# A change to a kernel

A Trainium2 kernel in raw Bass. Each change is traced through the code before it is run; then its result is given, and at the end why.

## The inputs

From the reference program:

~~~python
D_MODEL = 1024
BATCH = 1
SEQ = 2048
DEPTH = 1
D_MIX = D_MODEL
HEAD_DIM = 64
W_A = D_MIX // 4
W_B = D_MIX // 4
W_C = D_MIX - W_A - W_B
N_HEADS_A = W_A // HEAD_DIM
N_Q_HEADS = W_C // HEAD_DIM
GQA_GROUP = 4
N_KV_HEADS = N_Q_HEADS // GQA_GROUP
KV_W = N_KV_HEADS * HEAD_DIM
CHUNK = 128
CONV_WIDTH = 31
CONV_PAD = CONV_WIDTH // 2
WINDOW = 128
BLOCK = 128
N_BUCKETS = 32
MAX_DISTANCE = 128
LN_EPS = 1e-5
NEG_INF = -1e30
DEEPNORM_ALPHA = (2 * DEPTH) ** 0.25
DEEPNORM_BETA = (8 * DEPTH) ** -0.25
SPLITS = (W_A, W_A, W_A,
          W_B, W_B, W_B,
          W_C, KV_W, KV_W, W_C)
D_IN = 3 * W_A + 3 * W_B + 2 * W_C + 2 * KV_W
ATTN_WIDTH = 3 * D_MODEL // 4
N_ATTN_HEADS = ATTN_WIDTH // HEAD_DIM
CONV_WIDTH_2 = D_MODEL - ATTN_WIDTH
MIX_WIDTH = ATTN_WIDTH + CONV_WIDTH_2
IN_WIDTH = 4 * ATTN_WIDTH + 4 * CONV_WIDTH_2
CONV_K = 3
DILATED_PATTERNS = ((128, 1), (512, 4), (2048, 16))
ROPE_THETA = 10000.0
NORM_EPS = 1e-6
_drawn_inputs = setup_inputs
def setup_inputs(seed=0):
    out = dict(first_inputs(seed))
    for name, value in second_inputs(seed + 1).items():
        if name != "x":
            out[name + "_2"] = value
    return out
def setup_inputs(seed=0):
    import zlib
    import numpy as np
    out = dict(_drawn_inputs(seed))
    spreads = {}
    factors = {'gmlp_ln_g': 7.308,
     'gmlp_ln_b': 8.0,
     'b_spatial': 3.601,
     'conv_b': 8.0,
     'conv_ln_g': 6.17,
     'conv_ln_b': 8.0,
     'attn_sink': 64.0,
     'rel_bias': 3.238,
     'norm_pre_g_2': 3.735,
     'norm_post_g_2': 46.444}
    for name, (base, spread) in spreads.items():
        noise = np.random.default_rng([zlib.crc32(name.encode()), seed]).standard_normal(out[name].shape)
        drawn = base * np.exp(spread * noise) if base else spread * noise
        out[name] = __import__('jax').numpy.asarray(drawn.astype(out[name].dtype))
    for name, factor in factors.items():
        out[name] = (out[name] * factor).astype(out[name].dtype)
    return out
~~~

## The kernel

This version passes the check below. Parts that the changes do not touch are left out, as marked.

~~~python
import itertools
import concourse.bass as bass
from concourse import mybir
F32 = mybir.dt.float32
FR = mybir.dt.float32r
FH = mybir.dt.float16
BF = mybir.dt.bfloat16
ALU = mybir.AluOpType
ACT = mybir.ActivationFunctionType
S, D = 2048, 1024
NT = S // 128
NEG = -1e30
LN_EPS = 1e-5
RMS_EPS = 1e-6
DEEPNORM = 2 ** 0.25
PATTERNS = (1, 4, 16)
# ... lines 17 to 22 stand in the diff
        self.h, self.n, self.base = h, 0, 0
    def up(self, by=1):
        self.n += by
        return self.h, by
    def at(self, k):
        return self, (self.base + k if k > 0 else 0)
    def now(self):
        return self, self.n
# ... lines 31 to 33 left out
    def wait_ge(self, sem, value):
        if self.seen.get(sem, 0) < value:
            self.seen[sem] = value
            self.e.wait_ge(sem.h, value)
def two_block_program(nc, A, out, ctx, stack):
    pe, act, dve, pool, sp = (Engine(e) for e in (nc.tensor, nc.scalar, nc.vector, nc.gpsimd, nc.sync))
# ... lines 40 to 43 left out
    def sem(name):
        if name not in named:
            kind = kind_of(name)
            old = spare.get(kind)
            named[name] = old.pop() if old else Sem(ctx.enter_context(nc.semaphore(f"{name}_{next(serial)}")))
            named[name].base = named[name].n
        return named[name]
    def sems(name, n):
        return [sem(f"{name}{i}") for i in range(n)]
# ... lines 53 to 64 left out
        for eng in (act, dve, pool, sp):
            for s, n in new:
                eng.wait_ge(s, n)
    def scratch(name, shape, dt=F32):
        return nc.dram_tensor("scr_" + name, shape, dt, kind="Internal").ap()
    def f(ap):
        return ap.bitcast(F32)
    def sb(name, shape, dt=F32, scope=ctx):
        return scope.enter_context(nc.sbuf_tensor(name, shape, dt))
    def sbs(name, n, shape, dt=F32, scope=ctx):
        return [sb(f"{name}{i}", shape, dt, scope) for i in range(n)]
# ... lines 76 to 80 left out
        def take(self, freed):
            b = self.ids[self.n % len(self.ids)]
            self.n += 1
            before, bank_free[b] = bank_free[b], freed
            return banks[b], before
    ident = sb("ident", [128, 128])
# ... lines 87 to 93 left out
    cw2 = sb("cw2", [128, 2, 3])
    power = sb("power", [128, 16])
# ... lines 96 to 101 stand in the diff
    def sp_first_constants():
        for dst, src in ((ident[:], A["c_ident"]), (gT[:], A["ln_in_g"].rearrange("(t p) -> p t", p=128)),
                         (bT[:], A["ln_in_b"].rearrange("(t p) -> p t", p=128))):
            nc.sync.dma_start(dst, src, allow_slow_non_contiguous=True).then_inc(*c_first.up(16))
    def sp_other_constants():
        pairs = [(sink[:], A["attn_sink"].partition_broadcast(128).rearrange("p a h -> p (a h)")),
# ... lines 108 to 113 left out
        for dst, src in pairs:
# ... lines 115 to 117 left out
        ins = None
# ... lines 119 to 184 left out
    def norm_stage(tag, scope, src, gain, shift, gain_ready, x_ready, late, xh, xl, keep, wts, outs, heads, ones):
        begin()
        handed_over = hand_over() if late else ()
        x_in, v_out, h_out, l_out = sems("nx", 4), sems("vo", 2), sems("sh", 2), sems("sl", 2)
# ... lines 189 to 191 left out
        g_pw, g_one, g_bd = sem("g_pw"), sem("g_one"), sem("g_bd")
        d_bd, d_vs = sem("d_bd"), sem("d_vs")
        vt, vh = heads
        splits = [wts.chunks[n]["kind"][0] == "f" for n in range(3)]
# ... lines 196 to 202 stand in the diff
        if turned:
            vf = sbs(f"{tag}vf", 2, [128, 512], F32, scope)
# ... lines 205 to 213 left out
        work = [("load", 0)]
# ... lines 215 to 230 left out
        bk = Banks(range(8))
        turn_bank, v_bank, steps, n_mm, n_split, n_val = {}, {}, {}, 0, 0, 0
        for item in work:
# ... lines 234 to 373 left out
        def dve_bound(n):
            cols = slice(128, 256) if wts.chunks[n]["kind"] == "fv" else slice(0, 256)
            nc.vector.tensor_reduce(wmax[:, n, :], wts.raw[:, :, cols], mybir.AxisListType.X, ALU.max, apply_absolute_value=True).then_inc(*d_bd.up())
            dve.wait_ge(*d_bd.now())
            nc.vector.tensor_tensor(wmax[:, n, :], wmax[:, n, :], most[:, 0, :], ALU.mult).then_inc(*d_bd.up())
            dve.wait_ge(*d_bd.now())
            nc.vector.tensor_reduce(bound[:, n, 0:1], wmax[:, n, :], mybir.AxisListType.X, ALU.add).then_inc(*d_bd.up())
        def pool_bound(n):
            k = valued.index(n)
            pool.wait_ge(*d_bd.at(n_most + 3 * k + 3))
            nc.gpsimd.partition_all_reduce(bound[:, n, 1:2], bound[:, n, 0:1], 128, bass.bass_isa.ReduceOp.add).then_inc(*g_bd.up())
        def dve_fit(n):
            k = valued.index(n)
            dve.wait_ge(*g_bd.at(k + 1))
            nc.vector.tensor_scalar(bound[:, n, 0:1], bound[:, n, 1:2], 1e-30, VTOP, ALU.max, ALU.mult).then_inc(*d_vs.up())
            dve.wait_ge(*d_vs.now())
            nc.vector.reciprocal(fit[:, n:n + 1], bound[:, n, 0:1]).then_inc(*d_vs.up())
            at = 1 + n if ones else 0
            nc.vector.tensor_scalar(vback[:, at:at + 1], bound[:, n, 0:1], 0.5 if ones else 0.5 / PSCALE, None, ALU.mult).then_inc(*d_vs.up())
            dve.wait_ge(*d_vs.now())
# ... lines 394 to 419 left out
                            nc.vector.scalar_tensor_tensor(lbuf[(e - 1) % 2][:], bank[:], wts.chunks[n]["scale"], f(hbuf[(e - 1) % 2][:]),
                                                           ALU.mult, ALU.subtract).then_inc(*d_kl.up())
# ... lines 422 to 495 left out
        work, taps, n_bias, n_conv, n_ug = [], [], 0, -1, -1
# ... lines 497 to 517 left out
        bk, plan = Banks(range(6)), {}
# ... lines 519 to 522 left out
        for at, item in enumerate(work):
# ... lines 524 to 715 left out
        rows = {n: sb("row" + n, [128, 256], scope=scope) for n in ("ag", "ab", "cg", "cb")}
        work, open_ = [], [["ws", 0, 0]]
# ... lines 718 to 739 left out
        taken, used = {}, {}
        for kind, i, step in (x for x in work if x[0] in ("sp", "cb")):
# ... lines 742 to 746 left out
        bk, plan, n_mm, t_n, t_free = Banks(range(8)), {}, 0, 0, [(p_mm, 0)] * 2
        for at, item in enumerate(work):
# ... lines 749 to 841 left out
                    nc.vector.scalar_tensor_tensor(fbuf[i % 2][:], tbuf[t][:], 1.0, plan["bank", 1, i][0][:], ALU.add, ALU.mult).then_inc(*d_si.up())
# ... lines 843 to 957 left out
        bias = sb("bias", [128, 8, 384], scope=scope)
        kT = [sb(f"kT{n}", [128, S], FR, scope) for n in ("A", "B", "lA", "lB")]
        vt = sb("vt", [128, NT, 2 * 128], FH, scope)
# ... lines 961 to 963 left out
        pr = sbs("pr", 6, [128, 384], F32, scope)
# ... lines 965 to 967 left out
        q_in, g_in, k_in, b_in, v_in = sems("q", 2), sems("cg", 2), sems("k1", 4), sems("b1", 4), sems("v1", 4)
        p_s, p_pt, p_o = sem("p_s"), sem("p_pt"), sem("p_o")
        a_ph, a_ex, a_sk = sem("a_ph"), sem("a_ex"), sem("a_sk")
        d_mx, d_pl, d_nm, d_y, d_ns = sem("d_mx"), sem("d_pl"), sem("d_nm"), sem("d_y"), sem("d_ns")
        g_zero, g_y, g_w = sem("g_zero"), sem("g_y"), sem("g_w")
        wo.split_by(g_w, 2)
        N = 8 * NT
        units = []
        sbk, tbk, obk = Banks([0, 1, 2, 3]), Banks([4, 5]), Banks([6, 7])
# ... lines 977 to 1282 left out
        return [(x_out[t], x_out[t].base + 16) for t in range(4)]
    def rope_stage(scope, wts, first, xh, xl):
# ... lines 1285 to 1300 stand in the diff
            for x in tiles:
                bank, before = x["bank"]
                pe.wait_ge(*wts.ready[first + x["n"]])
                pe.wait_ge(*before)
                pe_dense("f", x["step"], x["g"], first + x["n"], wts, xh, xl, bank).then_inc(*p_mm.up())
        def act_program():
            for m in range(N):
                if m >= 2:
                    act_split(m - 2)
# ... lines 1310 to 1331 stand in the diff
                nc.vector.tensor_tensor(q[:], q[:], cosT[:, c:c + 512], ALU.mult).then_inc(*d_rp.up())
                nc.vector.tensor_tensor(r[:], r[:], sinT[:, c:c + 512], ALU.mult).then_inc(*d_rp.up())
                dve.wait_ge(*d_rp.now())
# ... lines 1335 to 1351 stand in the diff
            for m in range(N):
# ... lines 1353 to 1367 left out
    def gate_stage(scope, wts, first, xh, xl):
        begin()
        s_out, h_out, l_out = sems("sf", 3), sems("sh", 2), sems("sl", 2)
# ... lines 1371 to 1374 left out
        hbuf, lbuf = sbs("s3sh", 2, [128, 512], FR, scope), sbs("s3sl", 2, [128, 512], FR, scope)
        uin, acc = sb("uin", [128, S + 2], scope=scope), sb("acc2", [128, S], scope=scope)
        kinds = (("hc", 0), ("bg", 0), ("gate", 0), ("hc", 1), ("bg", 1), ("gate", 1), ("gate", 2))
        bk, tiles, t_n, t_free = Banks(range(8)), [], 0, [(p_mm, 0)] * 2
# ... lines 1379 to 1476 left out
        act_program()
# ... lines 1478 to 1503 stand in the diff
        for n, (j, d) in enumerate(pairs):
            nb = NT // d
            for g in range(16):
# ... lines 1507 to 1514 stand in the diff
        work, later, mixing, n_mix = [], [], [], 0
        mixes, mixed = [], {}
# ... lines 1517 to 1523 stand in the diff
                if part_:
                    list_.append(("mix", entry[0], part_))
                if part_ == "G":
# ... lines 1527 to 1537 stand in the diff
                work.append(("turn", s - 4))
            if 0 <= s - 1 < N:
# ... lines 1540 to 1542 left out
            if 0 <= s - 6 < N:
                work.append(("gather", s - 6))
                x = units[s - 6]
# ... lines 1546 to 1561 stand in the diff
                work += [("weights", 0), ("weights", 1)]
            if (g + 16 * PATTERNS.index(d) if d < 16 else 0) >= 8 and g % 2 == 0 and loading:
# ... lines 1564 to 1573 left out
        for n in range(NT):
# ... lines 1575 to 1581 left out
            mix_on(2, later)
# ... lines 1583 to 1596 stand in the diff
                    x["ob"] = n_ob - 1
            elif item[0] == "turn":
                units[item[1]]["t"] = tbk.take(d_pl.at(item[1] + 1))
            elif item[0] == "gather":
                x = units[item[1]]
                if x["g"] % 2 == 0:
                    on_act = x["d"] < 16 and x["g"] % 4 == 2
                    n_row[not on_act] += 1
                    o_bank = obk.take(a_row.at(n_row[0]) if on_act else d_row.at(n_row[1]))
# ... lines 1606 to 1617 stand in the diff
                    m["min"] = min_n
                if part_ in OPS:
                    mix_n[m["by"]] += OPS[part_]
                    after[item[1], part_] = (g_mix if m["by"] == "pool" else d_mix).at(mix_n[m["by"]])
                if part_ == "G":
                    y_n[m["by"]][m["slot"]] += 16
                    stored[item[1]] = (yp if m["by"] == "pool" else yo)[m["slot"]].at(y_n[m["by"]][m["slot"]])
# ... lines 1625 to 1643 stand in the diff
            src, heads, M, E, cdk = mix_views(m)
            t = m["t"]
            if part_ == "B":
                eng.wait_ge(*d_min.at(2 * m["min"]))
# ... lines 1648 to 1663 left out
            elif part_ == "G":
                eng.wait_ge(*done.now())
                V = [h[:, :, :, 0:64] for h in heads]
                for n in range(3):
                    e.tensor_tensor(V[n], V[n], cdk[:, n].unsqueeze(3).to_broadcast([128, 4, 2, 64]), ALU.mult).then_inc(*done.up())
                eng.wait_ge(*done.now())
                e.tensor_tensor(V[0], V[0], V[1], ALU.add).then_inc(*done.up())
                eng.wait_ge(*done.now())
# ... lines 1672 to 1678 stand in the diff
        def keys_of(x, k):
            d, r, b, nk = x["d"], x["r"], x["b"], x["nk"]
            if d == 16:
                return k[:].rearrange("p (g r a) -> p r g a", g=4, r=16)[:, r]
            if d == 4:
# ... lines 1684 to 1689 stand in the diff
                j, d, w, b, q, buf = x["j"], x["d"], x["w"], x["b"], qn[x["j"] % 2], kk[x["j"] % 2]
                bank, before = x["s"]
                if j == 0:
                    for c in range(x["g"] // 4 + 1 if d == 1 else 4):
                        pe.wait_ge(*q0_in[c].at(160))
                else:
                    pe.wait_ge(*qk_in[j % 2].at(160 * ((j + 1) // 2)))
                pe.wait_ge(*g_zero.at(4))
# ... lines 1698 to 1711 stand in the diff
                w, p = x["w"], pr[u % 4]
                bank, before = x["t"]
                pe.wait_ge(*before)
                pe.wait_ge(*a_ex.at(2 * u + 2))
                for hh in range(2):
                    for c in range(x["nk"]):
                        ins = nc.tensor.transpose(bank[:, w * hh + 128 * c:w * hh + 128 * c + 128], p[:, hh, 128 * c:128 * c + 128], ident[:])
# ... lines 1719 to 1725 stand in the diff
                pe.wait_ge(*d_pl.at(u + 1))
                pe.wait_ge(*values_at[x["n"]])
                if x["g"] % 2 == 0:
                    pe.wait_ge(*before)
                for hh in range(2):
                    c0 = 130 * (x["g"] % 2) + 65 * hh
                    for c in range(nk):
                        pc = slice(w * hh + 128 * c, w * hh + 128 * c + 128)
                        for m, (a, v_at, n) in enumerate(((ph, 0, 65), (ph, 66, 64), (pl, 0, 65))):
                            vc = slice(VW * hh + v_at, VW * hh + v_at + n)
# ... lines 1736 to 1756 stand in the diff
                act.wait_ge(*p_o.at(u - 2))
                nc.scalar.activation(pth[u % 3][:, 0:2 * x["w"]], x["t"][0][:, 0:2 * x["w"]], ACT.Copy, scale=PSCALE).then_inc(*a_ph.up())
# ... lines 1759 to 1769 stand in the diff
                    act.wait_ge(*p_o.at(u + 1))
                    act.wait_ge(*before_row(x))
                    nc.scalar.activation(rows_of(x), x["o"][0][:, 0:260].rearrange("p (g c) -> p g c", g=2), ACT.Copy).then_inc(*a_row.up())
# ... lines 1773 to 1776 left out
        def dve_unit(item):
            if item[0] == "scores":
                u, x = item[1], units[item[1]]
                w, row = x["w"], row_of(x)
# ... lines 1781 to 1792 stand in the diff
                w = 2 * x["w"]
                dve.wait_ge(*a_ph.at(u + 1))
                nc.vector.scalar_tensor_tensor(ptl[u % 3][:, 0:w], x["t"][0][:, 0:w], PSCALE, pth[u % 3][:, 0:w], ALU.mult, ALU.subtract).then_inc(*d_pl.up())
            elif item[0] == "gather":
                u, x = item[1], units[item[1]]
                if x["g"] % 2 == 1 and not x["row_by"]:
                    dve.wait_ge(*p_o.at(u + 1))
                    dve.wait_ge(*before_row(x))
                    nc.vector.tensor_copy(rows_of(x), x["o"][0][:, 0:260].rearrange("p (g c) -> p g c", g=2)).then_inc(*d_row.up())
            elif item[0] == "mix":
# ... lines 1803 to 1814 stand in the diff
                elif part_ == "E":
                    dve.wait_ge(*after[item[1], "D"])
                    nc.vector.reciprocal(M, M).then_inc(*d_rec.up())
                if m["by"] == "dve" and part_ in OPS:
                    mix_ops(dve, nc.vector, m, part_, d_mix)
        def pool_unit(item):
            if item[0] == "queries":
                c, x = item[1], units[copies[item[1]]]
                j, d, r, b = x["j"], x["d"], x["r"], x["b"]
                if j == 0:
                    for i in range(4):
                        pool.wait_ge(*q0_in[i].at(160))
# ... lines 1827 to 1837 stand in the diff
                    mix_ops(pool, nc.gpsimd, m, item[2], g_mix)
                    if item[2] == "G":
                        pool.wait_ge(*after[item[1], "G"])
                        nc.gpsimd.dma_start(mix_dst(m), gt[m["slot"]][:]).then_inc(*yp[m["slot"]].up(16))
        def sp_unit(item):
            if item[0] == "pair":
                _, j, parts, k = item
                c, hh, part_ = k // 10, k % 10 // 5, k % 5
                cols = slice(S // parts * c, S // parts * c + S // parts)
                done = q0_in[c] if parts > 1 else qk_in[j % 2]
                rows, own, buf = slice(128 * j + 64 * hh, 128 * j + 64 * hh + 64), slice(64 * hh, 64 * hh + 64), kk[j % 2]
                half = slice(64 * (part_ // 2), 64 * (part_ // 2) + 64)
# ... lines 1850 to 1864 stand in the diff
                u, x = item[1], units[item[1]]
                j, d, g = x["j"], x["d"], x["g"]
                if g % 4 == 3 and d > 1:
                    p = part[PATTERNS.index(d) - 1][j]
                    dst = (p.rearrange("(b p r) c -> r p b c", p=128, r=4)[g // 4] if d == 4 else
# ... lines 1870 to 1889 stand in the diff
                sp.wait_ge(*after[item[1], "G"])
                nc.sync.dma_start(mix_dst(m), gt[m["slot"]][:]).then_inc(*yo[m["slot"]].up(16))
# ... lines 1892 to 1911 stand in the diff
        pool_zeros()
# ... lines 1913 to 2052 left out
    qh, ql = scratch("qh", [512, S]), scratch("ql", [512, S])
    kh, kl = scratch("kh", [128, S]), scratch("kl", [128, S])
# ... lines 2055 to 2062 stand in the diff
    part = [[scratch(f"part{i}_{j}", [S, PW]) for j in range(6)] for i in range(2)]
    y2 = scratch("y2", [S, 768])
    def chunk(kind, cols, fast=False, scale=1.0):
        return dict(kind=kind, cols=cols, fast=fast, scale=scale)
# ... lines 2067 to 2085 left out
        wts = Weights("w1", sc, A["w_in"][0], chunks1)
# ... lines 2087 to 2095 left out
    with stack() as s1:
        Y = sb("Y", [128, NT, 512], scope=s1)
# ... lines 2098 to 2113 left out
        wts = Weights("w2", sc, A["w_in_2"], chunks2)
# ... lines 2115 to 2162 left out
~~~

## The check

Each version is built for the chip and then run in the instruction-level simulator with its race detector on. The run must end, and the outputs must be finite and agree with the reference within bounds. A version can fail by a data race, a semaphore race, a deadlock, NaN or inf, wrong values, a read of memory that it has not written, or a refusal by the build. The simulator fills memory that was never written with NaN and refuses most reads of bytes that still belong to an earlier tile.

## Change 1, to the kernel above

~~~diff
--- before.py
+++ after.py
@@ -17,6 +17,7 @@
 PSCALE = 1024.0
 VW = 130
 VTOP = 2.0 ** -14
+QLEAST = 2.0 ** -10
 PW = 132
 class Sem:
     def __init__(self, h):
@@ -96,6 +97,7 @@
     mu_in = sb("mu_in", [128, 16])
     rs_in = sb("rs_in", [128, 16])
     vback = sb("vback", [128, 4])
+    most, finv = sb("most", [128, 2, 8]), sb("finv", [128, 3])
     c_first, c_rest, g_set = sem("c_first"), sem("c_rest"), sem("g_set")
     FIRST, REST = (c_first, 48), (c_rest, 128)
     POWER = (g_set, 1)
@@ -196,7 +198,7 @@
         if any(splits):
             hbuf, lbuf = sbs(f"{tag}sh", 2, [128, 512], FR, scope), sbs(f"{tag}sl", 2, [128, 512], FR, scope)
         vo = sbs(f"{tag}vo", 2, [128, vt, vh, VW if ones else 128], FH, scope)
-        most, wmax = sb(f"{tag}most", [128, 2, 8], scope=scope), sb(f"{tag}wm", [128, 3, 8], scope=scope)
+        wmax = sb(f"{tag}wm", [128, 3, 8], scope=scope)
         bound, fit = sb(f"{tag}bd", [128, 3, 2], scope=scope), sb(f"{tag}fit", [128, 3], scope=scope)
         valued = [n for n in range(3) if wts.chunks[n]["kind"] != "f"]
         turned = wts.chunks[0]["kind"] == "fv"
@@ -1285,16 +1287,19 @@
         begin()
         h_out, l_out, r_in, c_in = sems("sh", 2), sems("sl", 2), sems("qr", 2), sem("ld0")
         p_mm, a_q, a_qh, d_rp, d_ql = sem("p_mm"), sem("a_q"), sem("a_qh"), sem("d_rp"), sem("d_ql")
-        hbuf, lbuf = sbs("s2sh", 2, [128, 512], FR, scope), sbs("s2sl", 2, [128, 512], FR, scope)
+        d_bd, d_vs, g_bd = sem("d_bd"), sem("d_vs"), sem("g_bd")
+        hbuf, lbuf = sbs("s2sh", 2, [128, 512], FH, scope), sbs("s2sl", 2, [128, 512], FH, scope)
+        wmax, bound, fit = sb("qwm", [128, 6, 8], scope=scope), sb("qbd", [128, 6, 2], scope=scope), sb("qfit", [128, 6], scope=scope)
         cosT, sinT = sb("cosT", [128, S], scope=scope), sb("sinT", [128, S], scope=scope)
         qf, qr = sbs("qf", 3, [128, 512], F32, scope), sbs("qr", 2, [128, 512], F32, scope)
         bk, tiles = Banks(range(8)), []
         for n in range(6):
-            dst, r0, scale = ((q2h, q2l), 256 * n, -0.125) if n < 3 else ((k2h, k2l), 256 * (n - 3), 1.0)
+            dst, r0 = ((q2h, q2l), 256 * n) if n < 3 else ((k2h, k2l), 256 * (n - 3))
+            wts.read[first + n] = d_bd.at(3 * n + 1)
             for g in range(4):
                 for step in range(2):
                     m = len(tiles)
-                    tiles.append(dict(n=n, g=g, step=step, dst=dst, r=r0 + 128 * step, c=512 * g, scale=scale, bank=bk.take(a_q.at(m + 1))))
+                    tiles.append(dict(n=n, g=g, step=step, dst=dst, r=r0 + 128 * step, c=512 * g, bank=bk.take(a_q.at(m + 1))))
             wts.spent[first + n] = p_mm.at(len(tiles))
         N = len(tiles)
         def pe_program():
@@ -1310,22 +1315,49 @@
                 x = tiles[m]
                 act.wait_ge(*p_mm.at(m + 1))
                 act.wait_ge(*d_ql.at(m - 2))
-                nc.scalar.activation(qf[m % 3][:], x["bank"][0][:], ACT.Copy, scale=x["scale"]).then_inc(*a_q.up())
+                act.wait_ge(*d_vs.at(3 * x["n"] + 3))
+                nc.scalar.activation(qf[m % 3][:], x["bank"][0][:], ACT.Identity, scale=fit[:, x["n"]:x["n"] + 1]).then_inc(*a_q.up())
             act_split(N - 2)
             act_split(N - 1)
         def stored(m, x):
             return x[:].rearrange("p (r a) -> p r a", r=16) if tiles[m]["n"] >= 3 else x[:]
         def taken(m, x):
             return x[:].rearrange("p (a r) -> p r a", r=16) if tiles[m]["n"] >= 3 else x[:]
+        def dve_bound(n):
+            dve.wait_ge(*wts.landed[first + n])
+            nc.vector.tensor_reduce(wmax[:, n, :], wts.raw[:], mybir.AxisListType.X, ALU.max, apply_absolute_value=True).then_inc(*d_bd.up())
+            dve.wait_ge(*d_bd.now())
+            nc.vector.tensor_tensor(wmax[:, n, :], wmax[:, n, :], most[:, 0, :], ALU.mult).then_inc(*d_bd.up())
+            dve.wait_ge(*d_bd.now())
+            nc.vector.tensor_reduce(bound[:, n, 0:1], wmax[:, n, :], mybir.AxisListType.X, ALU.add).then_inc(*d_bd.up())
+        def pool_bound(n):
+            pool.wait_ge(*d_bd.at(3 * n + 3))
+            nc.gpsimd.partition_all_reduce(bound[:, n, 1:2], bound[:, n, 0:1], 128, bass.bass_isa.ReduceOp.add).then_inc(*g_bd.up())
+        def dve_fit(n):
+            dve.wait_ge(*g_bd.at(n + 1))
+            nc.vector.tensor_scalar(bound[:, n, 0:1], bound[:, n, 1:2], QLEAST, VTOP, ALU.max, ALU.mult).then_inc(*d_vs.up())
+            dve.wait_ge(*d_vs.now())
+            nc.vector.reciprocal(fit[:, n:n + 1], bound[:, n, 0:1]).then_inc(*d_vs.up())
+            dve.wait_ge(*d_vs.now())
+            if n < 3:
+                nc.vector.tensor_scalar(fit[:, n:n + 1], fit[:, n:n + 1], -0.125, None, ALU.mult).then_inc(*d_vs.up())
+            else:
+                nc.vector.tensor_tensor(finv[:, n - 3:n - 2], bound[:, n, 0:1], bound[:, n - 3, 0:1], ALU.mult).then_inc(*d_vs.up())
         def act_split(m):
             act.wait_ge(*d_rp.at(3 * m + 3))
             act.wait_ge(*h_out[m % 2].at(16 * (m // 2)))
             act.wait_ge(*d_ql.at(m - 1))
             nc.scalar.activation(stored(m, hbuf[m % 2]), taken(m, qf[m % 3]), ACT.Copy).then_inc(*a_qh.up())
         def dve_program():
+            dve_bound(0)
+            dve_fit(0)
             for m in range(N):
                 x = tiles[m]
                 c, q, r = x["c"], qf[m % 3], qr[m % 2]
+                if m % 8 == 5 and x["n"] < 5:
+                    dve_bound(x["n"] + 1)
+                if m % 8 == 7 and x["n"] < 5:
+                    dve_fit(x["n"] + 1)
                 dve.wait_ge(*a_q.at(m + 1))
                 dve.wait_ge(*r_in[m % 2].at(64 * (m // 2 + 1)))
                 dve.wait_ge(*c_in.at(32))
@@ -1335,17 +1367,18 @@
                 nc.vector.tensor_tensor(q[:], q[:], r[:], ALU.add).then_inc(*d_rp.up())
                 dve.wait_ge(*a_qh.at(m + 1))
                 dve.wait_ge(*l_out[m % 2].at(16 * (m // 2)))
-                nc.vector.scalar_tensor_tensor(stored(m, lbuf[m % 2]), taken(m, q), 1.0, f(stored(m, hbuf[m % 2])), ALU.mult, ALU.subtract).then_inc(*d_ql.up())
+                nc.vector.scalar_tensor_tensor(stored(m, lbuf[m % 2]), taken(m, q), 1.0, stored(m, hbuf[m % 2]), ALU.mult, ALU.subtract).then_inc(*d_ql.up())
         def pool_program():
             for n in range(6):
+                pool_bound(n)
                 wts.pool_split(first + n + 1)
         def sp_store(m):
             x = tiles[m]
             dh, dl = (d[x["r"]:x["r"] + 128, x["c"]:x["c"] + 512] for d in x["dst"])
             sp.wait_ge(*a_qh.at(m + 1))
-            nc.sync.dma_start(dh, f(hbuf[m % 2][:])).then_inc(*h_out[m % 2].up(16))
+            nc.sync.dma_start(dh, hbuf[m % 2][:]).then_inc(*h_out[m % 2].up(16))
             sp.wait_ge(*d_ql.at(m + 1))
-            nc.sync.dma_start(dl, f(lbuf[m % 2][:])).then_inc(*l_out[m % 2].up(16))
+            nc.sync.dma_start(dl, lbuf[m % 2][:]).then_inc(*l_out[m % 2].up(16))
         def sp_program():
             nc.sync.dma_start(cosT[:], A["c_cos"]).then_inc(*c_in.up(16))
             nc.sync.dma_start(sinT[:], A["c_sin"]).then_inc(*c_in.up(16))
@@ -1478,26 +1511,24 @@
         pe_program()
     def dilated_stage(late_scope, out_dst):
         begin()
-        kept = sbs("kept", 2, [128, NT, PW], F32, late_scope)
-        cm, gt = sbs("cm", 2, [128, 4, 2, PW], F32, late_scope), sbs("gt", 2, [128, 4, 128], F32, late_scope)
-        ce, cd = sbs("ce", 2, [128, 4, 4, 2], F32, late_scope), sbs("cd", 2, [128, 4, 4, 2], F32, late_scope)
+        kept = sbs("kept", 3, [128, NT, PW], F32, late_scope)
+        cm, gt = sbs("cm", 4, [128, 4, 2, PW], F32, late_scope), sbs("gt", 4, [128, 4, 128], F32, late_scope)
+        ce, cd = sbs("ce", 4, [128, 4, 4, 2], F32, late_scope), sbs("cd", 4, [128, 4, 4, 2], F32, late_scope)
         wp = OutWeights("wp", late_scope, A["w_out_2"], 256, 2, None, None)
         scope = stack().__enter__()
-        qn, qs = sbs("qn", 2, [128, 2, S], FR, scope), sbs("qs", 6, [128, 2, 2, 128], FR, scope)
-        kk = [[sb(f"qk{n}{i}", [128, S], FR, scope) for n in ("kA", "kB", "lA", "lB")] for i in range(2)]
-        vr = sbs("v2", 2, [128, 16, 2 * VW], FH, scope)
-        ob = sbs("ob", 4, [128, 4, PW], F32, scope)
+        qn, qs = sbs("qn", 2, [128, 2, S], FH, scope), sbs("qs", 8, [128, 2, 2, 128], FH, scope)
+        kk = [[sb(f"qk{n}{i}", [128, S], FH, scope) for n in ("kA", "kB", "lA", "lB")] for i in range(2)]
+        vr = sbs("v2", 3, [128, 16, 2 * VW], FH, scope)
+        ob = sbs("ob", 8, [128, 4, PW], F32, scope)
         sm, pr = sbs("s2m", 3, [128, 2, 256], F32, scope), sbs("p2r", 4, [128, 2, 256], F32, scope)
         pth, ptl = sbs("p2h", 3, [128, 512], FH, scope), sbs("p2l", 3, [128, 512], FH, scope)
         mask2, both = sb("mask2", [128, 256], scope=scope), sb("both", [128, 2, 256], scope=scope)
-        own16, unit16 = sb("own16", [128, 3, 2, 128], BF, scope), sb("unit16", [128, 128], BF, scope)
-        m_in, qk_in, q0_in, v_in, o_out = sem("ld0"), sems("qk", 2), sems("qk0", 4), sems("v2", 2), sems("ob", 4)
-        cm_in, g_in, yp, yo = sems("cm", 2), sems("gt", 2), sems("yp", 2), sems("yo", 2)
+        m_in, qk_in, q0_in, v_in, o_out = sem("ld0"), sems("qk", 2), sems("qk0", 4), sems("v2", 3), sems("ob", 8)
+        cm_in, g_in, yp, yo = sems("cm", 4), sems("gt", 4), sems("yp", 4), sems("yo", 4)
         p_s, p_pt, p_o = sem("p_s"), sem("p_pt"), sem("p_o")
         a_ph, a_ex, a_row, a_mix = sem("a_ph"), sem("a_ex"), sem("a_row"), sem("a_mix")
         d_mx, d_pl, d_row, d_min, d_rec, d_mix = (sem("d_" + n) for n in ("mx", "pl", "row", "min", "rec", "mix"))
-        d_mask = sem("d_mask")
-        g_zero, g_mix, g_qs = sem("g_zero"), sem("g_mix"), sem("g_qs")
+        d_mask, g_zero, g_mix, g_qs = sem("d_mask"), sem("g_zero"), sem("g_mix"), sem("g_qs")
         pairs = [(j, d) for j in range(6) for d in (PATTERNS if j < 5 else PATTERNS[::-1])]
         N = 16 * len(pairs)
         units = []
@@ -1507,8 +1538,6 @@
                 r, b = g // nb, g % nb
                 nk = 2 if b else 1
                 units.append(dict(n=n, j=j, d=d, g=g, r=r, b=b, nk=nk, w=128 * nk, v0=r * nb + b - nk + 1))
-        for u in range(N):
-            units[u]["min"] = (units[u - 1]["min"] if u else 0) + units[u]["nk"]
         copies = [u for u in range(N) if units[u]["d"] > 1 and units[u]["g"] % 2 == 0]
         for c, u in enumerate(copies):
             units[u]["copy"] = units[u + 1]["copy"] = c
@@ -1517,7 +1546,7 @@
         def mix(j, quarter, final, delay, by, list_):
             t = len(mixes)
             mixes.append(dict(j=j, q=quarter, final=final, by=by, t=t))
-            mixing.append([t, [None] * delay + ["A"] + ([None] * 6 + ["B", None, "C", "D", None, "E", "F", "G"] if j < 5 else list("BCDEFG"))])
+            mixing.append([t, [None] * delay + ["A"] + ([None] * 9 + ["B", None, "C", "D", None, "E", "F", "G"] if j < 5 else list("BCDEFG"))])
         def mix_on(most, list_):
             for entry in mixing[:most]:
                 part_ = entry[1].pop(0)
@@ -1527,11 +1556,13 @@
                     mixed[mixes[entry[0]]["j"], mixes[entry[0]]["q"]] = entry[0]
                 if not entry[1]:
                     mixing.remove(entry)
-        pair_parts, loading = [], []
-        work += [("pair", 0, 4, k) for k in range(10)] + [("values", 0)] + [("pair", 0, 4, k) for k in range(10, 40)]
+        def pieces(n):
+            return [("values", n, k) for k in range(1 if pairs[n][1] == 16 else 16)]
+        loading, values_next = [], pieces(1)
+        work += [("pair", 0, 4, k) for k in range(10)] + pieces(0) + [("pair", 0, 4, k) for k in range(10, 40)]
         def step(s):
-            if s + 8 in copies:
-                work.append(("queries", copies.index(s + 8)))
+            if s + 12 in copies:
+                work.append(("queries", copies.index(s + 12)))
             if s < N:
                 work.append(("scores", s))
             if 0 <= s - 4 < N:
@@ -1546,16 +1577,18 @@
                 j, d, g = x["j"], x["d"], x["g"]
                 if g == 15 and d == 16 and j < 5:
                     for quarter in range(4):
-                        mix(j, quarter, quarter == 3, 9 * quarter, "pool", work)
+                        mix(j, quarter, quarter == 3, 8 * quarter, "pool", work)
                 if j == 5 and d == 1 and g % 4 == 3:
                     mix(j, g // 4, False, 0, "pool" if g == 3 else "dve", work)
         for s in range(N):
             n, g = s // 16, s % 16
             j, d = pairs[n]
             step(s)
-            mix_on(2 if (j, d) == (5, 1) else 4, work)
-            if g == 6 and n + 1 < len(pairs):
-                work.append(("values", n + 1))
+            mix_on(4 if (j, d) == (5, 1) else 8, work)
+            if g == 6 and n + 2 < len(pairs):
+                values_next += pieces(n + 2)
+            work += values_next[:2]
+            values_next = values_next[2:]
             if g == 7 and d == 1:
                 loading = [("pair", j + 1, 1, k) for k in range(10)] if j + 1 < 6 else []
             if (j, d, g) == (5, 4, 0):
@@ -1583,14 +1616,14 @@
             mix_on(2, later)
         later.append(("finish", NT - 1))
         sbk, tbk, obk = Banks([0, 1, 2, 3]), Banks([4, 5]), Banks([6, 7])
-        n_ob, n_row, row_at, o_bank, values_at, v_n = 0, [0, 0], {}, None, {}, [0, 0]
-        after, mix_n, stored, y_n = {}, {"pool": 0, "dve": 0}, {}, {"pool": [0, 0], "dve": [0, 0]}
+        n_ob, n_row, row_at, o_bank, values_at, v_n = 0, [0, 0], {}, None, {}, [0, 0, 0]
+        after, mix_n, stored, y_n = {}, {"pool": 0, "dve": 0}, {}, {"pool": [0] * 4, "dve": [0] * 4}
         mix_order, min_n, act_n = {}, 0, 0
         OPS = {"B": 3, "D": 5, "F": 4, "G": 6}
         for item in work + later:
             if item[0] == "scores":
                 x = units[item[1]]
-                x["s"] = sbk.take(d_mx.at(x["min"]) if x["nk"] == 2 else a_ex.at(2 * item[1] + 2))
+                x["s"] = sbk.take(d_mx.at(2 * item[1] + 2))
                 if x["d"] > 1:
                     if x["g"] % 4 == 0:
                         n_ob += 1
@@ -1606,12 +1639,12 @@
                 x["o"], x["row_by"], x["rows"] = o_bank, on_act, (a_row.at(n_row[0]), d_row.at(n_row[1]))
             elif item[0] == "values":
                 n = item[1]
-                v_n[n % 2] += 16 * (1 if pairs[n][1] == 16 else 16)
-                values_at[n] = v_in[n % 2].at(v_n[n % 2])
+                v_n[n % 3] += 16
+                values_at[n] = v_in[n % 3].at(v_n[n % 3])
             elif item[0] == "mix":
                 m, part_ = mixes[item[1]], item[2]
                 if part_ == "A":
-                    m["slot"], m["k"] = len(mix_order) % 2, len(mix_order)
+                    m["slot"], m["k"] = len(mix_order) % 4, len(mix_order)
                     mix_order[len(mix_order)] = item[1]
                 elif part_ == "B":
                     min_n += 1
@@ -1625,19 +1658,19 @@
         mix_of = {(m["j"], m["q"]): m["t"] for m in mixes}
         def before_row(x):
             if x["d"] == 1:
-                return after[mix_of[x["j"] - 2, 3], "G"] if x["j"] >= 2 else d_mx.at(0)
-            return o_out[x["ob"] % 4].at(16 * (x["ob"] // 4))
+                return after[mix_of[x["j"] - 3, 3], "G"] if x["j"] >= 3 else d_mx.at(0)
+            return o_out[x["ob"] % 8].at(16 * (x["ob"] // 8))
         def row_of(x):
-            return kept[x["j"] % 2][:, x["g"], :] if x["d"] == 1 else ob[x["ob"] % 4][:, x["g"] % 4, :]
+            return kept[x["j"] % 3][:, x["g"], :] if x["d"] == 1 else ob[x["ob"] % 8][:, x["g"] % 4, :]
         def rows_of(x):
             g = x["g"]
-            return kept[x["j"] % 2][:, g - 1:g + 1, 0:130] if x["d"] == 1 else ob[x["ob"] % 4][:, g % 4 - 1:g % 4 + 1, 0:130]
+            return kept[x["j"] % 3][:, g - 1:g + 1, 0:130] if x["d"] == 1 else ob[x["ob"] % 8][:, g % 4 - 1:g % 4 + 1, 0:130]
         def own_rows(m):
             n = next(n for n, p in enumerate(pairs) if p == (m["j"], 1))
             return 16 * n + (15 if m["j"] < 5 else 4 * m["q"] + 3)
         def mix_views(m):
             c, k = cm[m["slot"]], m["slot"]
-            src = [kept[m["j"] % 2][:, 4 * m["q"]:4 * m["q"] + 4, :], c[:, :, 0, :], c[:, :, 1, :]]
+            src = [kept[m["j"] % 3][:, 4 * m["q"]:4 * m["q"] + 4, :], c[:, :, 0, :], c[:, :, 1, :]]
             heads = [x[:, :, 0:130].rearrange("p t (h c) -> p t h c", h=2) for x in src]
             return src, heads, ce[k][:, 3], [ce[k][:, n] for n in range(3)], cd[k]
         def mix_ops(eng, e, m, part_, done):
@@ -1672,7 +1705,7 @@
                 e.tensor_tensor(V[0], V[0], V[2], ALU.add).then_inc(*done.up())
                 gv = gt[m["slot"]][:].rearrange("p t (h c) -> p t h c", h=2)
                 eng.wait_ge(*done.now())
-                eng.wait_ge(*g_in[m["slot"]].at(16 * (m["k"] // 2 + 1)))
+                eng.wait_ge(*g_in[m["slot"]].at(16 * (m["k"] // 4 + 1)))
                 e.tensor_tensor(gv, V[0], gv, ALU.mult).then_inc(*done.up())
         def mix_dst(m):
             return y2[512 * m["q"]:512 * m["q"] + 512, 128 * m["j"]:128 * m["j"] + 128].rearrange("(t p) c -> p t c", p=128)
@@ -1684,6 +1717,17 @@
                 return k[:].rearrange("p (g i r a) -> p r g i a", g=4, i=4, r=4)[:, r, b - nk + 1:b + 1]
             at = [512 * (c // 4) + 8 * (c % 4) for c in (b - nk + 1, b)]
             return bass.AP(k, at[0], [[S, 128], [at[1] - at[0], nk], [32, 16], [1, 8]] if nk > 1 else [[S, 128], [32, 16], [1, 8]])
+        def mask_of(x):
+            return (mask2[:] if x["d"] == 16 else both[:, PATTERNS.index(x["d"]), :])[:, 256 - x["w"]:256]
+        def load_values(e, n, k):
+            j, d = pairs[n]
+            nb, c, buf = NT // d, 2 * VW * j, vr[n % 3]
+            if d == 16:
+                e.dma_start(buf[:], v23.rearrange("(p r) c -> p r c", r=16)[:, :, c:c + 2 * VW]).then_inc(*v_in[n % 3].up(16))
+            else:
+                r, i, a = k % d, k // d, 8 * d
+                view = v23.rearrange("(b a i r) c -> r i a b c", a=a, i=16 // d, r=d)
+                e.dma_start(buf[a * i:a * i + a, r * nb:r * nb + nb, :], view[r][i][:, :, c:c + 2 * VW]).then_inc(*v_in[n % 3].up(16))
         def pe_unit(item):
             if item[0] == "scores":
                 u, x = item[1], units[item[1]]
@@ -1698,14 +1742,11 @@
                 pe.wait_ge(*before)
                 if d > 1:
                     pe.wait_ge(*g_qs.at(x["copy"] + 1))
-                if x["nk"] == 1:
-                    pe.wait_ge(*d_mask.at(9))
-                    nc.tensor.matmul(bank[:].rearrange("p (h k) -> p h k", h=2)[:, :, 0:128], unit16[:], own16[:, PATTERNS.index(d)], start=True, stop=False)
                 for hh in range(2):
                     dst = bank[:, 256 * hh:256 * hh + w]
-                    qx = q[:, hh, 128 * b:128 * b + 128] if d == 1 else qs[x["copy"] % 6][:, hh, x["g"] % 2, :]
-                    nc.tensor.matmul(dst, qx, keys_of(x, buf[hh]), start=x["nk"] == 2, stop=False)
-                    ins = nc.tensor.matmul(dst, qx, keys_of(x, buf[2 + hh]), start=False, stop=x["nk"] == 2 or hh == 1)
+                    qx = q[:, hh, 128 * b:128 * b + 128] if d == 1 else qs[x["copy"] % 8][:, hh, x["g"] % 2, :]
+                    nc.tensor.matmul(dst, qx, keys_of(x, buf[hh]), start=True, stop=False)
+                    ins = nc.tensor.matmul(dst, qx, keys_of(x, buf[2 + hh]), start=False, stop=True)
                 ins.then_inc(*p_s.up())
             elif item[0] == "turn":
                 u, x = item[1], units[item[1]]
@@ -1719,7 +1760,7 @@
                 ins.then_inc(*p_pt.up())
             elif item[0] == "gather":
                 u, x = item[1], units[item[1]]
-                w, nk, vt = x["w"], x["nk"], vr[x["n"] % 2]
+                w, nk, vt = x["w"], x["nk"], vr[x["n"] % 3]
                 ph, pl = pth[u % 3], ptl[u % 3]
                 bank, before = x["o"]
                 pe.wait_ge(*a_ph.at(u + 1))
@@ -1736,21 +1777,9 @@
                             ins = nc.tensor.matmul(bank[:, c0:c0 + n], a[:, pc], vt[:, x["v0"] + c, vc],
                                                    start=c == 0 and m == 0, stop=c == nk - 1 and m == 2)
                 ins.then_inc(*p_o.up())
-        def load_values(e, n):
-            j, d = pairs[n]
-            nb, c = NT // d, 2 * VW * j
-            if d == 16:
-                e.dma_start(vr[n % 2][:], v23.rearrange("(p r) c -> p r c", r=16)[:, :, c:c + 2 * VW]).then_inc(*v_in[n % 2].up(16))
-                return
-            k = 16 // d
-            view = v23.rearrange("(b a i r) c -> r i a b c", a=128 // k, i=k, r=d)
-            for r in range(d):
-                for i in range(k):
-                    rows = slice(128 // k * i, 128 // k * i + 128 // k)
-                    e.dma_start(vr[n % 2][rows, r * nb:r * nb + nb, :], view[r][i][:, :, c:c + 2 * VW]).then_inc(*v_in[n % 2].up(16))
         def act_unit(item):
-            if item == ("values", 0):
-                load_values(nc.scalar, 0)
+            if item[:2] == ("values", 0):
+                load_values(nc.scalar, 0, item[2])
             elif item[0] == "turn":
                 u, x = item[1], units[item[1]]
                 act.wait_ge(*p_pt.at(u + 1))
@@ -1759,11 +1788,10 @@
             elif item[0] == "exps":
                 u, x = item[1], units[item[1]]
                 w, row = x["w"], row_of(x)
-                act.wait_ge(*d_mx.at(x["min"]))
+                act.wait_ge(*d_mx.at(2 * u + 2))
                 act.wait_ge(*p_pt.at(u - 3))
                 for hh in range(2):
-                    scores = sm[u % 3][:, hh, :] if x["nk"] == 2 else x["s"][0][:, 256 * hh:256 * hh + 128]
-                    nc.scalar.activation(pr[u % 4][:, hh, 0:w], scores, ACT.Exp, bias=row[:, 130 + hh:131 + hh], scale=-1.0).then_inc(*a_ex.up())
+                    nc.scalar.activation(pr[u % 4][:, hh, 0:w], sm[u % 3][:, hh, 0:w], ACT.Exp, bias=row[:, 130 + hh:131 + hh], scale=-1.0).then_inc(*a_ex.up())
             elif item[0] == "gather":
                 u, x = item[1], units[item[1]]
                 if x["g"] % 2 == 1 and x["row_by"]:
@@ -1781,12 +1809,9 @@
                 dve.wait_ge(*p_s.at(u + 1))
                 dve.wait_ge(*a_ex.at(2 * (u - 2)))
                 dve.wait_ge(*before_row(x))
-                if x["nk"] == 1:
-                    nc.vector.tensor_reduce(row[:, 130:132], x["s"][0][:].rearrange("p (h k) -> p h k", h=2)[:, :, 0:128],
-                                            mybir.AxisListType.X, ALU.min).then_inc(*d_mx.up())
-                    return
+                dve.wait_ge(*m_in.at(16))
                 for hh in range(2):
-                    nc.vector.tensor_tensor_reduce(sm[u % 3][:, hh, :], x["s"][0][:, 256 * hh:256 * hh + w], both[:, PATTERNS.index(x["d"])], 1.0, -NEG,
+                    nc.vector.tensor_tensor_reduce(sm[u % 3][:, hh, 0:w], x["s"][0][:, 256 * hh:256 * hh + w], mask_of(x), finv[:, x["j"] // 2:x["j"] // 2 + 1], -NEG,
                                                    ALU.add, ALU.min, row[:, 130 + hh:131 + hh]).then_inc(*d_mx.up())
             elif item[0] == "rest":
                 u, x = item[1], units[item[1]]
@@ -1803,12 +1828,12 @@
                 m, part_ = mixes[item[1]], item[2]
                 src, _, M, _, _ = mix_views(m)
                 if part_ == "B":
-                    dve.wait_ge(*cm_in[m["slot"]].at(32 * (m["k"] // 2 + 1)))
+                    dve.wait_ge(*cm_in[m["slot"]].at(32 * (m["k"] // 4 + 1)))
                     for token in units[own_rows(m)]["rows"]:
                         dve.wait_ge(*token)
-                    dve.wait_ge(*d_mx.at(units[own_rows(m)]["min"]))
-                    if m["k"] >= 2:
-                        dve.wait_ge(*after[mix_order[m["k"] - 2], "G"])
+                    dve.wait_ge(*d_mx.at(2 * own_rows(m) + 2))
+                    if m["k"] >= 4:
+                        dve.wait_ge(*after[mix_order[m["k"] - 4], "G"])
                     nc.vector.tensor_tensor(M, src[0][:, :, 130:132], src[1][:, :, 130:132], ALU.min).then_inc(*d_min.up())
                     dve.wait_ge(*d_min.now())
                     nc.vector.tensor_tensor(M, M, src[2][:, :, 130:132], ALU.min).then_inc(*d_min.up())
@@ -1827,11 +1852,11 @@
                 else:
                     pool.wait_ge(*qk_in[j % 2].at(160 * ((j + 1) // 2)))
                 pool.wait_ge(*g_zero.at(4))
-                if c >= 6:
-                    pool.wait_ge(*p_s.at(copies[c - 6] + 2))
+                if c >= 8:
+                    pool.wait_ge(*p_s.at(copies[c - 8] + 2))
                 src = (qn[j % 2][:].rearrange("p h (b m r) -> p r h b m", b=4, r=4)[:, r, :, b:b + 2] if d == 4 else
                        qn[j % 2][:].rearrange("p h (m r) -> p h r m", r=16)[:, :, r:r + 2])
-                nc.gpsimd.tensor_copy(qs[c % 6][:], src).then_inc(*g_qs.up())
+                nc.gpsimd.tensor_copy(qs[c % 8][:], src).then_inc(*g_qs.up())
             elif item[0] == "mix":
                 m = mixes[item[1]]
                 if m["by"] == "pool" and item[2] in OPS:
@@ -1850,15 +1875,15 @@
                 if j >= 2:
                     sp.wait_ge(*p_s.at(48 * (j - 1)))
                 if part_ == 4:
-                    nc.sync.dma_start(f(buf[2 + hh][own, cols]), k2l[rows, cols]).then_inc(*done.up(16))
+                    nc.sync.dma_start(buf[2 + hh][own, cols], k2l[rows, cols]).then_inc(*done.up(16))
                 elif part_ % 2 == 0:
-                    nc.sync.dma_start(f(qn[j % 2][half, hh, cols]), (q2h, q2l)[hh ^ (part_ // 2)][rows, cols]).then_inc(*done.up(16))
+                    nc.sync.dma_start(qn[j % 2][half, hh, cols], (q2h, q2l)[hh ^ (part_ // 2)][rows, cols]).then_inc(*done.up(16))
                 else:
-                    nc.sync.dma_start(f(buf[hh][half, cols]), k2h[rows, cols]).then_inc(*done.up(16))
+                    nc.sync.dma_start(buf[hh][half, cols], k2h[rows, cols]).then_inc(*done.up(16))
             elif item[0] == "values" and item[1] > 0:
-                if item[1] >= 2:
-                    sp.wait_ge(*p_o.at(16 * (item[1] - 1)))
-                load_values(nc.sync, item[1])
+                if item[1] >= 3:
+                    sp.wait_ge(*p_o.at(16 * (item[1] - 2)))
+                load_values(nc.sync, item[1], item[2])
             elif item[0] == "weights":
                 wp.sp_load(item[1])
             elif item[0] == "gather":
@@ -1870,20 +1895,20 @@
                            p.rearrange("(p r) c -> p r c", r=16)[:, g - 3:g + 1, :])
                     for token in x["rows"]:
                         sp.wait_ge(*token)
-                    sp.wait_ge(*d_mx.at(x["min"]))
-                    nc.sync.dma_start(dst, ob[x["ob"] % 4][:]).then_inc(*o_out[x["ob"] % 4].up(16))
+                    sp.wait_ge(*d_mx.at(2 * u + 2))
+                    nc.sync.dma_start(dst, ob[x["ob"] % 8][:]).then_inc(*o_out[x["ob"] % 8].up(16))
             elif item[0] == "mix" and item[2] == "A":
                 m = mixes[item[1]]
                 j, q, k, slot = m["j"], m["q"], m["k"], m["slot"]
                 rows = slice(512 * q, 512 * q + 512)
-                for i in range(4):
-                    sp.wait_ge(*o_out[i].at(16 * (2 * j + 2)))
-                if k >= 2:
-                    sp.wait_ge(*after[mix_order[k - 2], "G"])
+                for i in range(8):
+                    sp.wait_ge(*o_out[i].at(16 * (j + 1)))
+                if k >= 4:
+                    sp.wait_ge(*after[mix_order[k - 4], "G"])
                 for n in range(2):
                     nc.sync.dma_start(cm[slot][:, :, n, :], part[n][j][rows, :].rearrange("(t p) c -> p t c", p=128)).then_inc(*cm_in[slot].up(16))
-                if k >= 2:
-                    sp.wait_ge(*stored[mix_order[k - 2]])
+                if k >= 4:
+                    sp.wait_ge(*stored[mix_order[k - 4]])
                 nc.sync.dma_start(gt[slot][:], sg2[rows, 128 * j:128 * j + 128].rearrange("(t p) c -> p t c", p=128)).then_inc(*g_in[slot].up(16))
             elif item[0] == "mix" and item[2] == "G" and mixes[item[1]]["by"] == "dve":
                 m = mixes[item[1]]
@@ -1892,20 +1917,14 @@
         def pool_zeros():
             for buf in kk:
                 for hh in range(2):
-                    nc.gpsimd.memset(f(buf[2 + hh][64 - 64 * hh:128 - 64 * hh, :]), 0.0).then_inc(*g_zero.up())
-        def in_order(x, d):
-            return x.rearrange("p (a r) -> p r a", r=16 // d)
+                    nc.gpsimd.memset(buf[2 + hh][64 - 64 * hh:128 - 64 * hh, :], 0.0).then_inc(*g_zero.up())
         def dve_masks():
-            nc.vector.tensor_copy(unit16[:], ident[:]).then_inc(*d_mask.up())
             dve.wait_ge(*m_in.at(16))
-            for n, d in enumerate(PATTERNS):
-                nc.vector.tensor_copy(own16[:, n, 0, :].rearrange("p (r a) -> p r a", r=16 // d), in_order(mask2[:, 128:256], d)).then_inc(*d_mask.up())
             for n, d in enumerate(PATTERNS[:2]):
                 for k in range(2):
-                    nc.vector.tensor_copy(both[:, n, 128 * k:128 * k + 128].rearrange("p (r a) -> p r a", r=16 // d),
-                                          in_order(mask2[:, 128 * k:128 * k + 128], d)).then_inc(*d_mask.up())
-            dve.wait_ge(*d_mask.now())
-            nc.vector.tensor_copy(own16[:, :, 1, :], own16[:, :, 0, :]).then_inc(*d_mask.up())
+                    cols = slice(128 * k, 128 * k + 128)
+                    nc.vector.tensor_copy(both[:, n, cols].rearrange("p (r a) -> p r a", r=16 // d),
+                                          mask2[:, cols].rearrange("p (a r) -> p r a", r=16 // d)).then_inc(*d_mask.up())
             dve.wait_ge(*d_mask.now())
         nc.sync.dma_start(mask2[:], A["c_mask2"]).then_inc(*m_in.up(16))
         dve_masks()
@@ -2055,8 +2074,8 @@
     v3 = scratch("v3", [S, 2 * 128], FH)
     x1 = scratch("x1", [S, D])
     toep, biasd = scratch("toep", [8, 512]), scratch("biasd", [128, 8, 384])
-    q2h, q2l = scratch("q2h", [768, S]), scratch("q2l", [768, S])
-    k2h, k2l = scratch("k2h", [768, S]), scratch("k2l", [768, S])
+    q2h, q2l = scratch("q2h", [768, S], FH), scratch("q2l", [768, S], FH)
+    k2h, k2l = scratch("k2h", [768, S], FH), scratch("k2l", [768, S], FH)
     v23 = scratch("v23", [S, 12 * VW], FH)
     sg2 = scratch("sg2", [S, 768])
     c2h, c2l = scratch("c2h", [256, S]), scratch("c2l", [256, S])
~~~

### Trace

1. The hunks in order.
   - Constants: `QLEAST` added. `most` moves from the norm stage to kernel scope, and `finv` [128,3] is new.
   - Rope stage: new semaphores `d_bd`, `d_vs`, `g_bd`; split buffers become FH; a bound, fit and product are computed per weight chunk; `wts.read` is set; the ACT scale becomes `fit`.
   - Dilated stage buffers: `kept` 2→3, `cm`/`gt`/`ce`/`cd` 2→4, `qs` 6→8, `vr` 2→3, `ob` 4→8. `qn`, `qs` and `kk` become FH. `own16` and `unit16` go.
   - Schedule: queries at `s + 12`, value loads cut into pieces, new mix delays.
   - Scores: the mask matmul goes, and every unit uses `tensor_tensor_reduce` with `mask_of` and a `finv` scale.
   - DRAM: q2/k2 scratch becomes FH.

2. Space. `kept` gains 8448 bytes, `cm` 8448, `gt` 4096, `ce`+`cd` 512, `vr` 8320, `ob` 8448: +38272. `qn` loses 16384, `qs` 4096, `kk` 32768, `own16`+`unit16` 1792: −55040. The dilated stage shrinks by 16768 bytes. 21504 bytes more stay in `late_scope`, against a far larger `scope`. The later total cannot be formed.

3. Rope, who writes the operands of the bound? `most[:, 0, :]` is written in the norm stage (lines left out), now under a name that survives it. `wts.raw` is read after `dve.wait_ge(*wts.landed[first + n])`. `wts.read[first + n] = d_bd.at(3 * n + 1)` is the first reduce of chunk n, the only one that reads raw. The lines that consult `wts.read` and place the loads are left out; the printed token is right.

4. Counts. `d_bd` rises 3 per chunk, and `pool_bound(n)` waits 3n+3. `g_bd` rises 1, and `dve_fit(n)` waits n+1. `d_vs` rises 3 on either branch, and ACT waits 3n+3. In `dve_fit` each dependent operation follows `dve.wait_ge(*d_vs.now())`, so the Trainium skill's warning (VectorE) that DRAIN does not protect a same-engine read closes here. The last `finv` write is d_vs 18. ACT waits for 18 before tile 40's Identity, and DVE waits `a_q.at(41)`, so it is complete before the next stage.

5. Can rope deadlock? ACT at tile 8 first does `act_split(6)`, then waits d_vs 6. DVE issues `dve_bound(1)` at tile 5 and `dve_fit(1)` at tile 7, before its wait for a_q 8. Tile 6 on DVE needs a_qh 7, which ACT issued before blocking. Pool does bound 0, split first+1, bound 1. If that split needs chunk 0 spent (p_mm 8), PE has eight banks and can reach tile 7. At the last boundary, tile 40, fit 5 is at DVE tile 39: same shape, no cycle in the printed lines.

6. Does fp16 overflow? |q| ≤ bound, and fit = 2^14/bound, so values stay under 16384, and rotation gives at most about 23170, below 65504. Queries are a further 8 times smaller. The low part is q minus its rounded high part, which fp16 holds for values well above its small end. `finv` is the product of the two reciprocal fits; chunk j//2 covers 256 rows, two j, which matches `x["j"] // 2`.

7. Does a masked score survive scaling? If the scale also covers the mask, QLEAST keeps each factor at 2^-24 or more, so 1e30·2^-48 ≈ 3.5e15 and the exponential is 0. Either placement of the scale works, and initial 1e30 stays above. The Trainium skill states a [P,1] per-partition operand is legal on VectorE; only one tensor input is in PSUM.

8. Masks. With nk=1, w=128, `mask_of` takes columns 128:256, the own block. For d=16 the natural order equals the old `in_order` with r=1. For d=1 and 4 `both` is written, and `dve.wait_ge(*d_mask.now())` follows. The removed PE wait `d_mask.at(9)` served only `own16`.

9. Score bank. For head 0 start, accumulate; then head 1 start in the same bank. The second start clears head 0's written bits, as the PSUM page says, but head 0's group has finished, and data stays. Reads are now DVE only, freed by `d_mx.at(2 * item[1] + 2)`; two increments per unit. `sm` at u waits a_ex 2(u−2), exactly unit u−3 done. `exps` reads `sm[..., 0:w]`, just written.

10. FH operands. `keys_of` counts elements, so strides hold. `qn`, `kk` and the scratches are all FH, so SP's DMAs do not cast. The upper zero halves are memset as FH, and g_zero reaches 4.

11. Values. `pieces(0)` on ACT: 16 items, v_in[0] reaches 256, as planned. For k=5, d=4: r=1, i=1, a=32, rows 32:64, identical to the old loops. Pair 3 is queued at s=22 and waits p_o 16; unit 15's gather is in step 21, earlier in the list. Pair 17 is queued at s=246, done by 254, first used at 272.

12. Queries. At step s the copy for unit s+12 waits for the copy eight back, unit s−4 or earlier, whose scores are already issued. For j=5, unit 240 is copied at s=228, and its pair parts were issued s=200 to 218. No cycle.

13. `ob`: eight groups per j, so slot i has 16(j+1) when mix A reads `part`. `before_row` waits 16·(ob//8), the previous use.

14. Mixes. j=0 starts at s=53; quarter 3 has 24+18=42 entries, ending near s=94. `kept[0]` is rewritten at unit 144 behind `after[mix_of[j-3,3],"G"]`; that cumulative Pool count covers all four quarters. Slots: k=20 (j=5) pops A at 281, and k=16's G was popped at 262; k=23 follows 293, k=19's G at 286. `cm_in` 32(k//4+1), `g_in` 16(k//4+1) and `stored` of k−4 share the slot. These close.

15. Semaphores grow by 13 names in the dilated stage, with spares reused; that sum cannot be formed here. The riskiest new access is DVE's read of `wts.raw` in `dve_bound`, closed by the `landed` wait and the `wts.read` token, though its consumer is not printed. Nothing traced fails, so the forecast is a pass.

Verdict before the run: it passes the check (chance of passing: 75 in 100).

### Result

The version passed the check. It also gave the right result on a Trainium2 chip.

## Why change 1 passed

A near version deadlocked:

~~~text
DeadlockException: Deadlock detected!
simulate(): machine quiescent with 42 timeline(s) still parked — deadlock:
  core 0 I-14308: parked on SemWait { wait: SyncWait { sync_type: semaphore, id: 139, ant_name: Some("a_sum_39"), wait_mode: sem_ge_imm, wait_value: Some(25), wait_reg: None }, receive_overhead_ns: 0 }
  core 0 I-14738: parked on SemWait { wait: SyncWait { sync_type: semaphore, id: 126, ant_name: Some("d_kl_26"), wait_mode: sem_ge_imm, wait_value: Some(134), wait_reg: None }, receive_overhead_ns: 35 }
[cut]
~~~

From that version to this one:

~~~diff
--- before.py
+++ after.py
@@ -1351,11 +1351,12 @@
         def dve_program():
             dve_bound(0)
+            dve_fit(0)
             for m in range(N):
                 x = tiles[m]
                 c, q, r = x["c"], qf[m % 3], qr[m % 2]
-                if m % 8 == 0:
-                    dve_fit(x["n"])
                 if m % 8 == 5 and x["n"] < 5:
                     dve_bound(x["n"] + 1)
+                if m % 8 == 7 and x["n"] < 5:
+                    dve_fit(x["n"] + 1)
                 dve.wait_ge(*a_q.at(m + 1))
                 dve.wait_ge(*r_in[m % 2].at(64 * (m // 2 + 1)))
~~~

The place most likely to break is the chunk boundary in the rope stage. Before tile 8's `ACT.Identity`, ACT waits `d_vs.at(3 * x["n"] + 3)`, which is 6 for chunk 1. ACT issues `act_split(7)` only in its next trip, m = 9. DVE tile 7 in turn needs that split: `dve.wait_ge(*a_qh.at(m + 1))` is 8.

In the near version `dve_fit(1)` stood at the head of DVE tile 8, behind that wait. DVE waited for a_qh 8, ACT waited for d_vs 6, and neither could move.

Now `if m % 8 == 7 and x["n"] < 5:` puts `dve_fit(x["n"] + 1)` ahead of all of tile 7's waits. DVE gets there because tile 6 needs no split past a_qh 7, and ACT issues `act_split(6)` before its d_vs wait. Tiles 15, 23, 31 and 39 repeat the shape.

The rule, from the code: an in-order queue must issue the fit before any wait that depends on the ACT tile using that fit.

The message parks one wait on `a_sum_39` and one on `d_kl_26`. `sem` reuses spare semaphores under their first names, so these are likely `a_q` and `d_bd`; their bases are not printed. The version passed in the simulator and, separately, on a chip.

The trace in hindsight. The forecast was right. Step 5 decided it: it puts `dve_fit(1)` at tile 7 and sees that a_qh 7 is issued before ACT blocks. It leaves out a_qh 8, the wait that closed the near version's cycle.

False words, none of them deciding:
- Step 1, "product are computed per weight chunk": the `finv` product is taken only for n of 3 to 5; chunks 0 to 2 take the -0.125 scale instead.
- Step 8, "served only `own16`": the removed matmul also read `unit16[:]`.
- Step 10, "upper zero halves": for hh = 1 the memset covers rows 0:64.
- Step 11, "first used at 272": unit 272's gather stands in step 278, by `s - 6`.

Steps 2, 3 and 15 left open the space total, the reader of `wts.read` and the semaphore total. Step 5 also rested on the unseen body of `pool_split`. The pass settles these for this run.

To carry over. When a per-chunk scale is computed on one engine's in-order queue and consumed by another in a software-pipelined loop, check at each chunk boundary that its issue point comes before every wait which needs the consumer to have moved past that boundary.
